# A change to a kernel

A Trainium2 kernel in Tile. Each change is traced through the code before it is run; then its result is given, and at the end why.

## The inputs

From the reference program:

~~~python
D_MODEL = 1024
BATCH = 1
SEQ = 1024
DEPTH = 1
GRID_W = 64
CTX_LEN = 256
D_SSM = D_MODEL // 2
SSM_GROUP_CH = 16
SSM_GROUPS = D_SSM // SSM_GROUP_CH
SSM_STATE = 64
D_POOL = D_MODEL // 2
POOL_WINDOWS = (2, 4, 8, 16)
POOL_GROUP_CH = D_POOL // len(POOL_WINDOWS)
FFN_HIDDEN = ((8 * D_MODEL // 3 + 255) // 256) * 256
RMS_EPS = 1e-6
DT_MIN = 1e-3
DT_MAX = 1e-1
kernel_name = "hybrid_s5_pool_prefix_dit_block"
_drawn_inputs = setup_inputs
def setup_inputs(seed: int = 0) -> dict:
    key = jax.random.key(seed)
    ks = jax.random.split(key, 28)
    f32 = jnp.float32
    def nrm(k, shape, scale):
        return jax.random.normal(k, shape, f32) * scale
    G, P, CH = SSM_GROUPS, SSM_STATE, SSM_GROUP_CH
    n_idx = jnp.arange(P, dtype=f32)
    return {
        "x": nrm(ks[0], (BATCH, SEQ, D_MODEL), 1.0),
        "c": nrm(ks[1], (BATCH, D_MODEL), 1.0),
        "ctx": nrm(ks[2], (BATCH, CTX_LEN, D_MODEL), 1.0),
        "c_ctx": nrm(ks[3], (D_MODEL,), 1.0),
        "w_mod": nrm(ks[4], (DEPTH, D_MODEL, 6 * D_MODEL), 0.5 * D_MODEL ** -0.5),
        "b_mod": nrm(ks[5], (DEPTH, 6 * D_MODEL), 0.01),
        "norm1_g": 1.0 + nrm(ks[6], (DEPTH, D_MODEL), 0.05),
        "norm2_g": 1.0 + nrm(ks[7], (DEPTH, D_MODEL), 0.05),
        "w_in": nrm(ks[8], (DEPTH, D_MODEL, D_SSM + D_POOL + 2 * D_MODEL), D_MODEL ** -0.5),
        "s5_a_re": -0.5 + nrm(ks[9], (DEPTH, 2, G, P), 0.01),
        "s5_a_im": math.pi * n_idx + nrm(ks[10], (DEPTH, 2, G, P), 0.01),
        "s5_log_dt": jax.random.uniform(ks[11], (DEPTH, 2, G), f32, math.log(DT_MIN), math.log(DT_MAX)),
        "s5_b_re": nrm(ks[12], (DEPTH, 2, G, P, CH), (2 * CH) ** -0.5),
        "s5_b_im": nrm(ks[13], (DEPTH, 2, G, P, CH), (2 * CH) ** -0.5),
        "s5_c_re": nrm(ks[14], (DEPTH, 2, G, CH, P), (2 * P) ** -0.5),
        "s5_c_im": nrm(ks[15], (DEPTH, 2, G, CH, P), (2 * P) ** -0.5),
        "s5_d": nrm(ks[16], (DEPTH, D_SSM), 0.5),
        "w_glu": nrm(ks[17], (DEPTH, D_SSM, D_SSM), D_SSM ** -0.5),
        "b_glu": nrm(ks[18], (DEPTH, D_SSM), 0.01),
        "pool_w": nrm(ks[19], (DEPTH, len(POOL_WINDOWS), POOL_GROUP_CH, POOL_GROUP_CH), POOL_GROUP_CH ** -0.5),
        "pool_scale": 1.0 + nrm(ks[20], (DEPTH, D_POOL), 0.1),
        "w_branch_a": nrm(ks[21], (DEPTH, D_SSM, D_MODEL), D_SSM ** -0.5),
        "w_branch_b": nrm(ks[22], (DEPTH, D_POOL, D_MODEL), D_POOL ** -0.5),
        "w_out": nrm(ks[23], (DEPTH, D_MODEL, D_MODEL), D_MODEL ** -0.5),
        "w_ffn_in": nrm(ks[24], (DEPTH, D_MODEL, 2 * FFN_HIDDEN), D_MODEL ** -0.5),
        "w_ffn_out": nrm(ks[25], (DEPTH, FFN_HIDDEN, D_MODEL), FFN_HIDDEN ** -0.5),
        "final_norm_g": 1.0 + nrm(ks[26], (D_MODEL,), 0.05),
    }
def setup_inputs(seed=0):
    import zlib
    import numpy as np
    out = dict(_drawn_inputs(seed))
    spreads = {}
    factors = {'ctx': 64.0,
     'c_ctx': 64.0,
     'b_mod': 5.765,
     'norm1_g': 6.41,
     'norm2_g': 3.575,
     's5_a_re': 64.0,
     's5_a_im': 64.0,
     's5_log_dt': 64.0,
     's5_b_re': 64.0,
     's5_b_im': 64.0,
     's5_c_re': 64.0,
     's5_c_im': 64.0,
     'w_glu': 8.0,
     'b_glu': 64.0,
     'pool_scale': 3.741}
    for name, (base, spread) in spreads.items():
        noise = np.random.default_rng([zlib.crc32(name.encode()), seed]).standard_normal(out[name].shape)
        drawn = base * np.exp(spread * noise) if base else spread * noise
        out[name] = __import__('jax').numpy.asarray(drawn.astype(out[name].dtype))
    for name, factor in factors.items():
        out[name] = (out[name] * factor).astype(out[name].dtype)
    return out
~~~

## The kernel

This version passes the check below. Parts that the changes do not touch are left out, as marked.

~~~python
import math
from collections import deque
from contextlib import ExitStack
import numpy as np
import concourse.bass as bass
import concourse.tile as tile
from concourse import mybir
from concourse.masks import make_identity
F32 = mybir.dt.float32
F32R = mybir.dt.float32r
I32 = mybir.dt.int32
AF = mybir.ActivationFunctionType
OP = mybir.AluOpType
# ... lines 14 to 19 left out
def half_pi_parts():
    parts, rest = [], math.pi / 2
    for _ in range(4):
        e = math.floor(math.log2(abs(rest)))
        q = 2.0 ** (e - 9)
        p = round(rest / q) * q
        parts.append(p)
        rest -= p
# ... lines 28 to 34 left out
class Weights:
# ... lines 36 to 55 left out
    def prep(self):
# ... lines 57 to 69 left out
        nc.scalar.activation(hi, src, AF.Copy)
# ... lines 71 to 82 left out
class Kernel:
# ... lines 84 to 90 left out
    def pool(self, name, side="left", bufs=1, space=None):
        kw = {"space": space} if space is not None else {"side": side, "reuse_waits": "tile"}
        return self.tc.tile_pool(name=name, bufs=bufs, **kw)
    def tmp(self):
        return self.const.tile([128, 512], F32, name="tmp", bufs=3)
    def raw(self):
        return self.wp.tile([128, 2048], F32, name="raw", bufs=2)
    def wt(self):
        return self.wp.tile([128, 1024], F32R, name="wt", bufs=5)
# ... lines 100 to 109 left out
    def rstd(self, pool, ss, n, tag, bufs=1):
        nc = self.nc
        new = lambda x: pool.tile([128, n], F32, name=tag + x, bufs=bufs)
        v, w, y, t = new("v"), new("w"), new("y"), new("t")
        nc.vector.tensor_scalar(v, ss, 1.0 / D, EPS, op0=OP.mult, op1=OP.add)
        nc.vector.tensor_scalar(w, ss, -0.5 / D, -0.5 * EPS, op0=OP.mult, op1=OP.add)
        nc.vector.tensor_scalar(y.bitcast(I32), v.bitcast(I32), -0.5, 1597463007.0,
                                op0=OP.mult, op1=OP.add)
        for _ in range(3):
            if n == 1:
                nc.vector.scalar_tensor_tensor(t, y, w, y, op0=OP.mult, op1=OP.mult)
            else:
                nc.vector.tensor_tensor(t, y, y, op=OP.mult)
                nc.vector.tensor_tensor(t, t, w, op=OP.mult)
            nc.vector.scalar_tensor_tensor(y, t, 1.5, y, op0=OP.add, op1=OP.mult)
        return y
# ... lines 126 to 130 left out
    def run(self):
# ... lines 132 to 134 left out
        self.ps = es.enter_context(self.pool("ps", bufs=8, space=bass.MemoryType.PSUM))
# ... lines 136 to 193 left out
        self.bp = es.enter_context(self.pool("bpool", side="right"))
# ... lines 195 to 224 left out
        at = 0
# ... lines 226 to 231 left out
    def constants(self):
        nc, const = self.nc, self.const
        self.ident = const.tile([128, 128], F32, name="ident")
        make_identity(nc, self.ident)
# ... lines 236 to 244 left out
    def warm_up(self):
        nc = self.nc
        p = self.psum()
        for i in range(12):
            nc.tensor.matmul(p[:, :128], self.ident, self.ident, start=True, stop=True)
        nc.scalar.activation(self.cols[:, 0:1], self.sgn, AF.Silu)
    def columns(self, i):
        nc, rows = self.nc, self.rows[i]
        n, at = rows.shape[0], (0, 16, 72)[i]
        p = self.psum()
        nc.tensor.transpose(p[:, :n], rows, self.ident[:n, :n])
# ... lines 256 to 261 left out
        if i == 2:
            nc.tensor.transpose(p[:16, 96:128], self.drow, self.ident[:32, :32])
# ... lines 264 to 278 left out
    def modulate(self, p, w, m, z, dst):
        nc = self.nc
        tmp = self.tmp()
        nc.scalar.activation(tmp[:, :w], p[:, :w], AF.Identity, scale=m[:, 2 + z:3 + z], bias=m[:, z:z + 1])
        nc.vector.tensor_copy(dst[0], tmp[:, :w])
        nc.gpsimd.tensor_tensor(dst[1], tmp[:, :w], dst[0].bitcast(F32), op=OP.subtract)
    def startup(self, hs):
# ... lines 286 to 295 left out
        def load_mod_part(kp, s, k0=0, n=8):
            if k0 == 0:
                wm[kp, s] = (ep.tile([128, 8, 256], F32, name=f"wm{kp}{s}") if kp < 2 else
                             sp.tile([128, 8, 256], F32, name="wm", bufs=2))
# ... lines 300 to 306 left out
        def load_slab(k):
            w = sp.tile([128, 384], F32, name="slab", bufs=3)
            nc.sync.dma_start(w, self.w_in[0, k * 128:k * 128 + 128, 512:896])
            slab_raw[k] = w
        def split_slab(k):
            t = self.wt()
            hi, lo = t[:, 0:384], t[:, 384:768]
            nc.scalar.activation(hi, slab_raw[k], AF.Copy)
# ... lines 315 to 320 left out
        def scales(t0, n):
            r = self.rstd(sp, ss[:, t0:t0 + n], n, f"r{t0}")
# ... lines 323 to 326 left out
        def mod_rows(kp):
            rows[kp] = sp.tile([2, 2, 256], F32, name="mrow", bufs=2)
            p = self.psum()
            for s in range(2):
                for k in range(8):
                    nc.tensor.matmul(p[:2, s * 256:s * 256 + 256], self.cols[:, k:k + 9:8], wm[kp, s][:, k],
                                     start=(k == 0 and s == 0), stop=(k == 7), skip_group_check=True)
            nc.vector.tensor_copy(rows[kp].rearrange("z s m -> z (s m)"), p[:2])
        def mod_cols(kts):
            p = self.psum()
            for kt in kts:
                for s in range(2):
                    c = (kt % 2) * 128
                    nc.tensor.transpose(p[:, (kt % 2) * 4 + 2 * s:(kt % 2) * 4 + 2 * s + 2],
                                        rows[kt // 2][:, s, c:c + 128], self.ident[:2, :2])
            for kt in kts:
                m, o = self.mods[:, kt], (kt % 2) * 4
                nc.vector.tensor_scalar(m[:, 0:2], p[:, o:o + 2], self.cols[:, 16 + kt:17 + kt], None, op0=OP.add)
                nc.vector.tensor_scalar(m[:, 2:4], p[:, o + 2:o + 4], self.cols[:, 24 + kt:25 + kt],
                                        self.cols[:, 64 + kt:65 + kt], op0=OP.add, op1=OP.mult)
        def trans(kt, hh):
            p = self.psum()
            for i in range(4):
                nc.tensor.transpose(p[:, i * 128:i * 128 + 128], x3[:, 4 * hh + i, kt * 128:kt * 128 + 128], self.ident)
            dst = [a[:, kt, hh * 512:hh * 512 + 512] for a in self.h]
            self.modulate(p, 512, self.mods[:, kt], 0, dst)
        def mm(kt, q):
            wh, wl = slabs[kt]
            a = tuple(x[:, kt, q * 512:q * 512 + 512] for x in self.h)
            for j in range(3):
                c = slice(j * 128, j * 128 + 128)
                self.mm3([self.ub[j][q]], wh[:, c], wl[:, c], [a], kt == 0, kt == 7)
# ... lines 359 to 404 left out
        trans(0, 0)
        trans(1, 0)
        squares(7)
        scales(4, 4)
        trans(2, 0)
# ... lines 410 to 417 left out
        trans(3, 0)
# ... lines 419 to 421 left out
        trans(0, 1)
        self.drain(6)
        mm(2, 0)
        trans(1, 1)
        self.drain(6)
        mm(3, 0)
        trans(2, 1)
# ... lines 429 to 431 left out
        trans(3, 1)
# ... lines 433 to 435 left out
        trans(4, 0)
# ... lines 437 to 440 left out
        trans(4, 1)
# ... lines 442 to 444 left out
        trans(5, 0)
# ... lines 446 to 451 left out
        trans(5, 1)
# ... lines 453 to 455 left out
        trans(6, 0)
        trans(6, 1)
# ... lines 458 to 462 left out
        trans(7, 0)
        trans(7, 1)
# ... lines 465 to 479 left out
    def scale_ctx(self, sp):
# ... lines 481 to 487 left out
        r = self.rstd(sp, ss[:, 0], 2, "rc")
        for t in range(2):
            nc.vector.tensor_scalar(self.xc[:, t], self.xc[:, t], r[:, t:t + 1], None, op0=OP.mult)
    def input_proj(self):
# ... lines 492 to 515 left out
        for kt in range(8):
            if kt == 2:
                self.mm_ub(7, 0)
            if kt == 5:
# ... lines 520 to 523 left out
            for t in range(2):
                nc.tensor.transpose(p[:, t * 128:t * 128 + 128], self.xc[:, t, kt * 128:kt * 128 + 128], self.ident)
            self.modulate(p, 256, self.mods[:, kt], 1, [b[:, kt] for b in hc])
            if kt >= 5:
# ... lines 528 to 539 left out
        for m in range(4):
            ps = self.proj(hc, side)
            ut = ut if m == 0 else new_ut()
            for q in range(2):
                nc.scalar.activation(ut[:, 4 - 4 * q:8 - 4 * q, 0:128][:, ::-1],
                                     ps[q].rearrange("p (t n) -> p t n", t=4), AF.Copy)
            nc.scalar.activation(ut[:, :, 128:160][:, ::-1], ps[2][:, :256].rearrange("p (t n) -> p t n", t=8), AF.Copy)
# ... lines 547 to 563 left out
    def pool_diff(self, ep, j):
# ... lines 565 to 568 left out
        up = ep.tile([128, 80, 16], F32, name="up", bufs=2)
# ... lines 570 to 576 left out
        while True:
            a, b = (1, 0) if width == 2 else (width // 4, width // 4)
            s = ep.tile([128, 80, 16], F32, name="s", bufs=3)
# ... lines 580 to 589 left out
        dn = ep.tile([128, 80, 16], F32, name="s", bufs=3)[:, 0:64].rearrange("p (t i) b -> p t i b", t=8)
# ... lines 591 to 603 left out
    def s5_trans_a(self):
        nc, par = self.nc, self.bpar
        p = self.psum()
        for i in range(3):
            nc.tensor.transpose(p[:, i * 64:i * 64 + 64], self.nat[:, i].rearrange("q s p -> q (s p)"),
                                self.ident[:64, :64])
# ... lines 610 to 626 left out
    def s5_trans_b(self, kind, hf):
# ... lines 628 to 630 left out
        for c in range(8):
            nc.tensor.transpose(p[:, c * 64:c * 64 + 64], self.nats[kind][hf * 8 + c], self.ident[:64, :64])
        v = p.rearrange("p (c q) -> p q c", c=8)
        if kind == "c":
            nc.scalar.activation(own, v, AF.Copy, scale=self.nsgn)
        else:
            nc.scalar.activation(own, v, AF.Copy)
        nc.scalar.activation(exc[0:64], v[64:128], AF.Copy)
        nc.scalar.activation(exc[64:128], v[0:64], AF.Copy)
# ... lines 640 to 650 left out
    def s5_discretize_a(self):
# ... lines 652 to 666 left out
        def ts(a, s1, op0, s2=None, op1=None, o=None):
            o = new() if o is None else o
            if op1 is None:
                V.tensor_scalar(o, a, s1, None, op0=op0)
            else:
                V.tensor_scalar(o, a, s1, s2, op0=op0, op1=op1)
# ... lines 673 to 697 left out
        are, aim, ldt = (self.aparam[:, i] for i in range(3))
# ... lines 699 to 786 left out
    def build_e(self, sp):
        nc = self.nc
        sh = [128, 4, 16, 8]
        before = None
        for i in range(17):
# ... lines 792 to 803 left out
            if before:
                e, dst = before
                p = self.psum()
                for g in range(4):
                    nc.tensor.transpose(p[:, g * 128:g * 128 + 128], e[:, g].rearrange("p c t -> p (c t)"), self.ident)
                et = sp.tile([128, 960], F32, name="out", bufs=2)[:, :512]
                nc.scalar.activation(et, p, AF.Copy)
# ... lines 811 to 814 left out
    def ef_tiles(self, sp):
        return sp.tile([128, 576], F32, name="ef", bufs=4), sp.tile([128, 576], F32, name="eft", bufs=2)
    def build_f(self, sp):
        nc = self.nc
        sh = [128, 4, 9, 16]
        before, ends = None, None
        kb = {}
        def end(u):
            dg = sp.tile([16, 16, 4], F32, name="dg")
            nc.vector.tensor_tensor(dg, self.ident[:16, :16, None].to_broadcast([16, 16, 4]),
# ... lines 825 to 829 left out
        for i in range(18):
            u, d = i // 2, 1 - i % 2
            if i < 16:
                if d == 1:
                    kb[u] = sp.tile([128, 960], F32, name="out", bufs=2)[:16].rearrange("c (n g) -> c n g", g=4)
# ... lines 835 to 847 left out
            if before:
# ... lines 849 to 853 left out
                for g in range(4):
                    nc.tensor.matmul(p[:16, g * 128:g * 128 + 128], self.own_exc["b"][:, 0][:, bd * 32 + bu * 4 + g],
                                     f[:, g, bd:bd + 8].rearrange("p s c -> p (s c)"),
                                     start=True, stop=True, skip_group_check=True)
                v = p[:16].rearrange("p (g n) -> p n g", g=4)
                if bd == 1:
                    nc.scalar.activation(kb[bu][:, 0:128], v, AF.Copy)
                else:
                    nc.scalar.activation(kb[bu][:, 128:240], v[:, 16:128], AF.Copy)
# ... lines 863 to 866 left out
    def chunk_states(self, es):
# ... lines 868 to 871 left out
        def load_u(m, q=nc.sync):
            U[m] = ep.tile([128, 8, 160], F32, name="U", bufs=3)
            q.dma_start(U[m], self.uT[m].rearrange("(g c) t n -> (c t) g n", g=8))
        def load_e(m, d, q=nc.sync):
            ET[m, d] = ep.tile([128, 8, 128], F32, name="ET", bufs=4)
# ... lines 877 to 887 left out
        for m in range(4):
            for d in range(2):
                for g0, n in ((0, 3), (3, 3), (6, 2)):
                    p = self.psum()
                    for i in range(n):
                        nc.tensor.matmul(p[:, i * 160:i * 160 + 160], ET[m, d][:, g0 + i], U[m][:, g0 + i],
                                         start=True, stop=True, skip_group_check=True)
                    pv = p[:, :n * 160].rearrange("p (g n) -> p g n", g=n)
                    v = V[d][:, 1 - d:9 - d, m * 8 + g0:m * 8 + g0 + n].rearrange("p i g b -> p g i b")
                    nc.scalar.activation(v[:, :, :, 0:16], pv[:, :, 0:128].rearrange("p g (i b) -> p g i b", b=16),
                                         AF.Copy)
                    nc.scalar.activation(v[:, :, :, 16:20], pv[:, :, 128:160].rearrange("p g (i b) -> p g i b", b=4),
                                         AF.Copy)
# ... lines 901 to 905 left out
    def scan_steps(self):
# ... lines 907 to 919 left out
        def swap(d, src, n):
            A.activation(sw[d][0:64, :, :n], src[64:128], AF.Copy)
            A.activation(sw[d][64:128, :, :n], src[0:64], AF.Copy)
# ... lines 923 to 935 left out
        X = work[:, 0:4].rearrange("p (z i) (s q) -> p z (i s) q", z=2, q=64)
        tot = [V[0][:, 8], V[1][:, 0]]
        for lo, first, n in ((16, 0, 4), (0, 4, 15)):
# ... lines 939 to 942 left out
            A.activation(X[0:64, 1, first:first + n], X[64:128, 0, first:first + n], AF.Copy)
            A.activation(X[64:128, 1, first:first + n], X[0:64, 0, first:first + n], AF.Copy)
# ... lines 945 to 955 left out
        for d in range(2):
            x, xs = (X[:, z, 3:19, d * 32:d * 32 + 32].rearrange("p b g -> p g b") for z in range(2))
            A.activation(T[d], x if d == 0 else x[:, :, ::-1], AF.Copy)
            Ts.append(xs if d == 0 else xs[:, :, ::-1])
# ... lines 960 to 972 left out
    def f_loads(self, fp, m):
        nc = self.nc
        Fw = fp.tile([128, 2, 8, 128], F32, name="Fw", bufs=2)
        nc.sync.dma_start(Fw, self.Fd[m])
        M = fp.tile([128, 2, 128, 4], F32, name="M", bufs=2)
        nc.sync.dma_start(M.rearrange("p u n g -> p (u n g)"), self.Md[m].rearrange("c t u w -> (c t) (u w)"))
        U = fp.tile([128, 8, 128], F32, name="U2", bufs=2)
        nc.sync.dma_start(U, self.uT[m].rearrange("(g c) t n -> (c t) g n", g=8)[:, :, 0:128])
        return Fw, M, U
    def f_phase(self, fp, m, loads):
# ... lines 983 to 985 left out
        for hf in range(2):
            p = self.psum()
            for i in range(4):
                g = hf * 4 + i
                o = p[:, i * 128:i * 128 + 128]
                nc.tensor.matmul(o, M[:, hf, :, i], U[:, g], start=True, stop=False, skip_group_check=True)
                for d in range(2):
                    nc.tensor.matmul(o, Fw[:, d, g], self.V[d][:, d:d + 8, m * 8 + g, 0:16],
                                     start=False, stop=(d == 1), skip_group_check=True)
# ... lines 995 to 999 left out
    def at1(self, dt=F32R):
        return self.ap1.tile([128, 512], dt, name="a1", bufs=36)
    def at2(self, dt=F32R):
        return self.ap2.tile([128, 512], dt, name="a2", bufs=32)
    def ld(self, src=None):
        t = self.bp.tile([128, 512], F32, name="ld", bufs=7)
# ... lines 1006 to 1008 left out
    def split_a(self, src, new, eng=None, sub=None):
        hi, lo = new(), new()
        if eng:
            eng.tensor_copy(hi, src)
        else:
            self.nc.scalar.activation(hi, src, AF.Copy)
        (sub or self.nc.gpsimd).tensor_tensor(lo, src, hi.bitcast(F32), op=OP.subtract)
        return hi, lo
    def mod_sections(self, todo, work=None, sums=None):
        nc = self.nc
        w, acc, at = {}, {}, [0]
# ... lines 1020 to 1026 left out
        def finish(h):
# ... lines 1028 to 1032 left out
            for j in range(4):
                nc.tensor.matmul(p[:, j:j + 1], a[:, j * 128:j * 128 + 128], self.ones[:, 0:1],
                                 start=(j == 0), stop=True, skip_group_check=True)
# ... lines 1036 to 1046 left out
        def steps():
            for i in range(ahead):
                load(i)
            for i in range(n):
# ... lines 1051 to 1053 left out
                if k == 0:
                    a = self.at1(F32) if work is None else sums[:, h]
# ... lines 1056 to 1068 left out
    def late_gates(self):
# ... lines 1070 to 1072 left out
        def tiles():
# ... lines 1074 to 1079 left out
            for i, (kind, j, q, _) in enumerate(srcs):
                if i + 3 < len(srcs):
                    got.append(self.ld(srcs[i + 3][3]))
                (ds if kind == "d" else ys).setdefault(j, []).append(
                    self.split_a(got[i], self.at1, nc.vector, nc.vector if i % 2 else None))
                yield
        def pool_mm(j):
# ... lines 1087 to 1089 left out
            for q in range(2):
                t = self.tmp()
                nc.vector.tensor_scalar(t, ps[q], self.cols[:, 80 + j:81 + j], None, op0=OP.mult)
                row.append(self.split_a(t, self.at1, nc.vector))
            self.yb.append(row)
        tiles = tiles()
# ... lines 1096 to 1111 left out
    def branch(self, acts, left, side=None):
        wh, wl = self.W8.take(min(2, left))
        ps = [self.psum() for _ in range(2)]
        for k in range(4):
            self.mm3(ps, wh[:, k], wl[:, k], acts[k], k == 0, k == 3)
            if side:
                next(side, None)
        return ps
    def branches(self):
        nc = self.nc
        ya = []
        for m in range(4):
            ps = self.branch(self.ys, 2, self.sections)
            if m == 3:
                self.flush_sections()
            ts = []
            for q in range(2):
                t, u = self.ld(), self.ld()
                nc.scalar.activation(t, ps[q], AF.Sigmoid, bias=self.cols[:, 84 + m:85 + m])
                hi, lo = self.ys[m][q]
                nc.vector.tensor_tensor(u, hi.bitcast(F32), lo.bitcast(F32), op=OP.add)
                nc.vector.tensor_tensor(t, t, u, op=OP.mult)
                ts.append(t)
            ya.append([self.split_a(t, self.at2, nc.vector) for t in ts])
        self.g1row = self.row(self.gd[0], "g1row")
        merged = []
        def load_gates(m):
            return [[self.ld(self.sigd[c][m][:, q * 512:q * 512 + 512]) for q in range(2)] for c in "ba"]
        g = load_gates(0)
        for m in range(8):
            pb = self.branch(self.yb, 15 - 2 * m)
            gb, ga = g
            for q in range(2):
                nc.vector.tensor_tensor(gb[q], pb[q], gb[q], op=OP.mult)
            pa = self.branch(ya, 14 - 2 * m)
            if m + 1 < 8:
                g = load_gates(m + 1)
            for q in range(2):
                nc.vector.tensor_tensor(ga[q], pa[q], ga[q], op=OP.mult)
            for q in range(2):
                nc.vector.tensor_tensor(ga[q], ga[q], gb[q], op=OP.add)
            merged.append([self.split_a(ga[q], self.at2 if m < 4 else self.at1) for q in range(2)])
            if m >= 5:
                self.out_weights(m - 5, 0)
        return merged
    def out_weights(self, k, q):
        w = self.ld(self.w_out[0, k * 128:k * 128 + 128, q * 512:q * 512 + 512])
        self.nc.vector.tensor_tensor(w, w, self.g1row[:, q * 512:q * 512 + 512], op=OP.mult)
        self.W[k, q] = self.split_a(w, self.at1 if q == 0 else self.at2)
    def out_proj(self, merged):
        nc, W = self.nc, self.W
        def mm(p, k, t, q):
            s = slice((t % 4) * 128, (t % 4) * 128 + 128)
            mh, ml = (a[:, s] for a in merged[k][t // 4])
            wh, wl = W[k, q]
            nc.tensor.matmul(p, mh, wh, start=(k == 0), stop=False)
            nc.tensor.matmul(p, mh, wl, start=False, stop=False)
            nc.tensor.matmul(p, ml, wh, start=False, stop=(k == 7))
        x1 = [[None, None] for _ in range(8)]
        xl = {}
        def load_x(t, q):
            src = bass.AP(tensor=self.x.tensor, offset=self.x.offset + t * D + q * 512,
                          ap=[[8 * D, 8], [64 * D, 16], [1, 512]])
            xl[t, q] = self.ld(src)
        def evac(p, t, q):
            x1[t][q] = self.at1(F32)
            nc.vector.tensor_tensor(x1[t][q], p, xl.pop((t, q)), op=OP.add)
        ps = [self.psum() for _ in range(8)]
        for k in range(8):
            if k + 3 < 8:
                self.out_weights(k + 3, 0)
            self.out_weights(k, 1)
            if k >= 6:
                load_x(2 * k - 12, 0)
                load_x(2 * k - 11, 0)
            for t in range(8):
                mm(ps[t], k, t, 0)
                if k == 7:
                    if t + 4 < 8:
                        load_x(t + 4, 0)
# ... lines 1192 to 1212 stand in the diff
        self.W8.prep()
        for t in range(8):
            p = self.psum()
            for k in range(8):
                mm(p, k, t, 1)
            if t + 2 < 8:
# ... lines 1219 to 1227 stand in the diff
        for q in range(2):
            nc.scalar.activation(self.tmp(), xt[q], AF.Square, accum_out=ss[:, q:q + 1])
        s1 = bp.tile([128, 1], F32, name=tag + "s1", bufs=2)
        nc.vector.tensor_tensor(s1, ss[:, 0:1], ss[:, 1:2], op=OP.add)
        return self.rstd(bp, s1, 1, tag, 2)
    def ffn(self, x1, h2, trans1):
        nc = self.nc
        hid, wo = {}, {}
        w_out = self.w_ffn_out[0]
        def load_wo(m):
            for q in range(2):
                wo[m, q] = self.ld(w_out[m * 128:m * 128 + 128, q * 512:q * 512 + 512])
        def split_wo(m):
            for q in range(2):
                w = wo[m, q]
                nc.vector.tensor_tensor(w, w, self.g2row[:, q * 512:q * 512 + 512], op=OP.mult)
                wo[m, q] = self.split_a(w, self.at1 if m % 2 == 0 else self.at2)
        def mms(ps, w, qs):
            for k in range(8):
                self.mm3([ps[q] for q in qs], w[0][:, k], w[1][:, k], [h2[k][q] for q in qs], k == 0, k == 7)
        def evac(m, pg, pu, qs):
            ts = [self.tmp() for _ in qs]
            for t, q in zip(ts, qs):
                nc.scalar.activation(t, pg[q], AF.Silu)
            for t, q in zip(ts, qs):
                nc.vector.tensor_tensor(t, t, pu[q], op=OP.mult)
            for t, q in zip(ts, qs):
                hid[m, q] = self.split_a(t, self.at2)
        def part_a(m, sides=()):
            todo = [m - 1, m] if m % 2 and m > 1 else [0, 1] if m == 2 else []
            for i in todo[:1]:
                load_wo(i)
            pg = [self.psum() for _ in range(2)]
            mms(pg, self.W8.take(), (0, 1))
            for side in sides[:1]:
                side()
            for i in todo[:1]:
                split_wo(i)
            for i in todo[1:]:
                load_wo(i)
            pu = [self.psum() for _ in range(2)]
            mms(pu, self.W8.take(), (0, 1))
            for side in sides[1:]:
                side()
            for i in todo[1:]:
                split_wo(i)
            evac(m, pg, pu, (0, 1))
        def part_a_halves(m, between):
            wg = self.W8.take()
            wu = self.W8.take(0)
            for q in range(2):
                pg, pu = {q: self.psum()}, {q: self.psum()}
                mms(pg, wg, (q,))
                if q == 1:
                    self.W8.prep()
                mms(pu, wu, (q,))
                evac(m, pg, pu, (q,))
                if q == 0:
                    between()
        def mm_b(p, m, t, q, first, last):
            ah, al = (a[:, (t % 4) * 128:(t % 4) * 128 + 128] for a in hid[m, t // 4])
            wh, wl = wo[m, q]
            nc.tensor.matmul(p, ah, wh, start=first, stop=False)
            nc.tensor.matmul(p, ah, wl, start=False, stop=False)
            nc.tensor.matmul(p, al, wh, start=False, stop=last)
        def part_b(ms, done=None):
            for t in range(8):
                for q in range(2):
                    p = self.psum()
                    for m in ms:
                        mm_b(p, m, t, q, m == ms[0], m == ms[-1])
                    nc.vector.tensor_tensor(x1[t][q], x1[t][q], p, op=OP.add)
                if done:
                    done(t)
        sections = self.mod_sections((5,))
        def between():
            trans1()
            for _ in range(8):
                next(sections, None)
        def rest():
            for _ in sections:
                pass
        def flush():
            self.flush_sections()
            self.g2row = self.row(self.gd[1], "g2row")
        part_a_halves(0, between)
        self.fin = self.row(self.final_norm_g, "g1row")
        for b in range(NB - 1):
            part_a(2 * b + 1, (rest, flush) if b == 0 else ())
# ... lines 1317 to 1324 left out
        part_b(range(2 * NB - 4, 2 * NB), lambda t: self.finish(x1[t], t))
    def finish(self, xt, t):
        nc = self.nc
        r = self.row_rstd(xt, "f")
# ... lines 1329 to 1357 left out
~~~

## The check

Each version is built for the chip and then run in the instruction-level simulator with its race detector on. The run must end, and the outputs must be finite and agree with the reference within bounds. A version can fail by a data race, a semaphore race, a deadlock, NaN or inf, wrong values, a read of memory that it has not written, or a refusal by the build. The simulator fills memory that was never written with NaN and refuses most reads of bytes that still belong to an earlier tile. Tile gives a tile its slot at its first write; tiles of one tag take their slots in the order in which the code first writes them, while other ready work may be reordered; a deadlock over slots is found when the kernel is built. The race detector takes semaphore waits and drains, with what follows from them, as order. Queue order serves between TensorE's matmuls and transposes, except in the row-tile case below; on another engine it does not order a compute instruction's write after an earlier compute instruction's read, whatever the distance. It also counts as data races, when nothing orders them, two engines on one PSUM bank and 32-partition quadrant, reads included; two matmuls from different row tiles of one tiling mode into one bank and quadrant; and two Pool instructions in which different Q7 cores both read or both write the same 16 partitions, the cores being counted from each operand's start partition. A wait on an engine's compute instruction covers its earlier compute instructions. Most reads of SBUF or PSUM bytes last written under another tensor's name are refused, padding included.

## Change 1, to the kernel above

~~~diff
--- before.py
+++ after.py
@@ -1192,21 +1192,22 @@
                     evac(ps[t], t, 0)
         h2 = [[None, None] for _ in range(8)]
         sh2, sc2 = self.section[3], self.section[4]
-        diag = {}
+        rs, xs = {}, {}
         def norm(t):
-            r = self.row_rstd(x1[t], "n")
-            diag[t] = self.bp.tile([128, 128], F32, name="diag", bufs=6)
-            nc.vector.tensor_scalar(diag[t], self.ident, r, None, op0=OP.mult)
-        def trans(hh):
-            for kt in range(8):
+            rs[t] = self.row_rstd(x1[t], "n")
+        def scale(hh, q):
+            for t in range(4 * hh, 4 * hh + 4):
+                xs[t] = self.at1(F32)
+                nc.scalar.activation(xs[t], x1[t][q], AF.Copy, scale=rs[t])
+        def trans(hh, q):
+            for kt in range(4 * q, 4 * q + 4):
                 p = self.psum()
                 for i in range(4):
-                    t = hh * 4 + i
-                    nc.tensor.matmul(p[:, i * 128:i * 128 + 128], x1[t][kt // 4][:, (kt % 4) * 128:(kt % 4) * 128 + 128],
-                                     diag[t], start=True, stop=True, skip_group_check=True)
+                    nc.tensor.transpose(p[:, i * 128:i * 128 + 128],
+                                        xs[hh * 4 + i][:, (kt % 4) * 128:(kt % 4) * 128 + 128], self.ident)
                 tm = self.tmp()
                 nc.vector.tensor_scalar(tm, p, sc2[:, kt:kt + 1], sh2[:, kt:kt + 1], op0=OP.mult, op1=OP.add)
-                h2[kt][hh] = self.split_a(tm, self.at2 if kt < 4 else self.at1)
+                h2[kt][hh] = self.split_a(tm, self.at2 if kt < 4 else self.at1, None, nc.vector if kt % 2 else None)
         load_x(0, 1)
         load_x(1, 1)
         self.W8.prep()
@@ -1219,9 +1220,18 @@
                 load_x(t + 2, 1)
             evac(p, t, 1)
             norm(t)
+            if t == 4:
+                scale(0, 0)
             if t == 5:
-                trans(0)
-        return x1, h2, lambda: trans(1)
+                trans(0, 0)
+                scale(0, 1)
+            if t == 6:
+                trans(0, 1)
+        def rest():
+            for q in range(2):
+                scale(1, q)
+                trans(1, q)
+        return x1, h2, rest
     def row_rstd(self, xt, tag):
         nc, bp = self.nc, self.bp
         ss = bp.tile([128, 2], F32, name=tag + "ss", bufs=2)
~~~

### Trace

1. The diff, hunk by hunk.
- Hunk 1a: the dict `diag` and its tag "diag" (`bufs=6`, pool `bp`) go. `norm(t)` now only keeps `rs[t] = self.row_rstd(x1[t], "n")`, a [128, 1] tile of tag "ny".
- Hunk 1b: new `scale(hh, q)` writes four tiles `xs[t] = self.at1(F32)` (tag "a1", `bufs=36`) on ScalarE, with `scale=rs[t]`.
- Hunk 1c: `trans(hh, q)` covers four `kt`, transposes `xs` with `self.ident` into one PSUM tile each, and sends the subtraction of `split_a` to VectorE for odd `kt`.
- Hunk 2: the calls move to t = 4, 5, 6 and to `rest()`, which `ffn` runs as `trans1()`.

2. Slots of the tile that `rs[t]` names. `row_rstd` ends in `return self.rstd(bp, s1, 1, tag, 2)`. In `rstd`, `new = lambda x: pool.tile([128, n], F32, name=tag + x, bufs=bufs)`, and `y` is returned. So every `rs[t]` has tag "ny" with two slots. Its first write is `nc.vector.tensor_scalar(y.bitcast(I32), v.bitcast(I32), ...)`. Tiles of one tag are first written in code order: rs[0], rs[1], up to rs[7]. rs[t+2] needs a slot, so at most two of them live at once.

3. Readers of `rs[t]` before and after. Before, the only outside reader was `tensor_scalar(diag[t], self.ident, r, ...)` inside `norm(t)`, so each y was released at once and the long life was carried by "diag" with six slots. That block and its release are gone. Now the readers are in `scale`:
- rs[0..3]: `scale(0, 0)` at t = 4 and `scale(0, 1)` at t = 5.
- rs[4..7]: `scale(1, 0)` and `scale(1, 1)` in `rest()`.
In code order rs[0] to rs[5] are all written before the last read of rs[0]: six live tiles against two slots. Does reordering of ready work save this? That needs the second read of rs[0] to run before rs[2] is written.

4. What the second read of rs[0] waits on. It is `nc.scalar.activation(xs[t], x1[t][q], AF.Copy, scale=rs[t])` with t = 0, q = 1. Its inputs x1[0][1] and rs[0] are ready early. Its output is a new tile of tag "a1", and this instruction is that tile's first write. The first writes of tag "a1" in code order, from the loop over t:
- t = 0..4: x1[0][1] ... x1[4][1], from `x1[t][q] = self.at1(F32)` in `evac`.
- t = 4: xs[0], xs[1], xs[2], xs[3] of `scale(0, 0)`, called A0..A3 here.
- t = 5: x1[5][1]; `trans(0, 0)` has kt 0..3 and uses `self.at2`; then xs[0..3] of `scale(0, 1)`, called B0..B3.
B0 is first written after A3, and so after A2, because they share the tag.

5. Closing the loop.
- A2's write reads rs[2].
- rs[2] needs an "ny" slot. The two are held by rs[0] and rs[1], which were first written before it.
- rs[0] is released after B0's write, rs[1] after B1's write.
- B0 and B1 come after A2 in the first-write order of "a1".
So A2 waits on rs[2], rs[2] on B0 or B1, and both on A2. Does a free slot in "a1" break it? It does not: the wait is one of order within the tag, not of count. The cycle holds on every schedule, and a deadlock over slots is found when the kernel is built.

6. The second half has the same shape. `rest()` runs `scale(1, 0)`, `trans(1, 0)`, `scale(1, 1)`. rs[4] and rs[5] would hold both slots until the q = 1 copies, which follow xs[6] of q = 0 in tag "a1", and that copy reads rs[6]. It is a second cycle, behind the first.

7. Count of "a1" slots, at `scale(0, 0)`. Printed holders: merged[4..7], 4 × 2 × 2 = 16 tiles from `self.at2 if m < 4 else self.at1`, read by `mm(p, k, t, 1)`. The q = 0 halves of these (8 tiles) are last read at t = 3, since `merged[k][t // 4]`. W[k, 0] is done after the first pass. x1[.][0] is 8, x1[0..4][1] is 5, A0..A3 is 4. The sum is 8 + 8 + 5 + 4 = 25. At t = 5 add x1[5][1] and B0..B3: at most 30. `mod_sections` can take more through `self.at1(F32) if work is None`; some of its lines are left out. At t = 6, `trans(0, 1)` adds 8 tiles for kt 4..7 with A released: 8 + 8 + 7 + 4 + 8 = 35 of 36. This is tight, and the printed holders fit.

8. Indices and values. With q = 0, kt = 0..3 reads columns 0..511 of xs, which hold x1[t][0]; with q = 1, kt = 4..7 and `kt % 4` read x1[t][1]. This equals the old `x1[t][kt // 4]`. `xs[t]` is rebound by `scale(0, 1)` only after `trans(0, 0)` has been traced, and `trans(0, 1)` at t = 6 picks up B0..B3. The old matmul gave x1ᵀ·diag(r), element x1[j, c]·r[j]; the new path scales row j by r[j] and transposes, the same value. h2[0..7][0] is complete at t = 6, before `part_a_halves` reads it, and h2[.][1] is filled by `trans1()` in `between()` before q = 1.

9. Legality of new operands. A Copy with a [128, 1] scale operand: the Trainium skill, "ScalarE: Activation LUTs", states that scale and bias may be per-partition pointer operands, and `rs[t]` is fp32 in SBUF. The transposes take fp32 SBUF input and write fp32 [128, 128] at columns 0, 128, 256, 384 of one bank; the Trainium skill, "PSUM — Partial Sum Buffer", cites four packed transposes in a bank as fine because nothing accumulates. All 512 columns are written before `tensor_scalar(tm, p, ...)` reads them. `(sub or self.nc.gpsimd).tensor_tensor(lo, src, hi.bitcast(F32), ...)` on VectorE has two SBUF inputs, both starting at partition 0, so the quadrant hang does not apply.

10. Neighbours on the engines. On ScalarE the new copies sit among the `AF.Square` activations, which read x1 and write `tmp`, and the `hi` copies. xs is written by ScalarE and read by TensorE, `hi` by ScalarE and read by VectorE; each is a tracked tile dependency for which Tile emits the wait. No semaphore is written by hand. Space shrinks by the six diag slots, 3072 bytes per partition.

11. Weighing. Values, shapes and operands check out, and the "a1" count fits by one on the printed lines. The fault that is certain is the cycle of step 5: two "ny" slots held by rs[0] and rs[1] until copies that the order of tag "a1" places behind a copy needing rs[2]. The forecast is a deadlock over slots, reported at build, before any simulated instruction runs.

Verdict before the run: it deadlocks (chance of passing: 4 in 100).

### Result

The version deadlocked.

~~~text
DeadlockException: Deadlock detected!
Tile ld_5738 (needed by I-5739, InstDMACopy from kernel.py::1026) is waiting for a slot of tag 'ld' (without tag= or offset=, a tile's tag is its name) of pool 'bpool' (bufs=7); all of that tag's slots are held by ld_5155, ld_5204, ld_5253, ld_5302, ld_5359, ld_5734, ld_5736.
Tile ny_5217 (needed by I-5221, InstTensorScalarPtr from kernel.py::116) is waiting for a slot of tag 'ny' (without tag= or offset=, a tile's tag is its name) of pool 'bpool' (bufs=2); all of that tag's slots are held by ny_5119, ny_5168.
If the tiles on a line above must be live at the same time, raise bufs= for their tag or give some of them another tag.
  line 1363, in kernel: with _tile.TileContext(nc, schedule_with_timeline_sim=True) as tc:
~~~

## Trying a fix

Step 5 found it: ny_5217, third in tag "ny" (`bufs=2`), waits on ny_5119 and ny_5168, which are rs[0] and rs[1]. The full "ld" line is likely a consequence. The repair must give each `rs[t]` a long-lived slot, as "diag" did.

~~~diff
--- before.py
+++ after.py
@@ -1195,5 +1195,7 @@
         rs, xs = {}, {}
         def norm(t):
-            rs[t] = self.row_rstd(x1[t], "n")
+            r = self.row_rstd(x1[t], "n")
+            rs[t] = self.bp.tile([128, 1], F32, name="nkeep", bufs=8)
+            nc.vector.tensor_copy(rs[t], r)
         def scale(hh, q):
             for t in range(4 * hh, 4 * hh + 4):
~~~

Each "ny" tile is now released by the copy inside its own `norm`, and eight slots hold all eight scales, so neither half closes a cycle. The new slots need far less space than the removed "diag". The risk is tag "a1": in `rest()`, x1 16, h2[4..7] 16 and the last four xs fill 36 of 36 once the first four are released. Only a left-out holder would break that. Chance of passing: 86 in 100.

The patched version passed the check.

The run confirms that keeping each scale in its own "nkeep" slot lets the build finish and the values agree; the patched version was not run on a chip. The patch cures the fault and keeps the whole change. It costs eight small VectorE copies and eight [128, 1] slots. The word "must" in the try is too strict: making both copies of a tile right after its `norm` would also free its "ny" slot, though it would hold more "a1" tiles at once; that is untested here. A separate tag per `t` in the call of `row_rstd` would be another place to mend, untested here.

## Why change 1 failed

The rule is Tile's: a tile takes its slot at its first write, and tiles of one tag are first written in code order. A tile that is read after later tiles of its tag are written needs a slot for that whole span. In the passing kernel `diag[t]` (`bufs=6`) read `r` inside `norm(t)`, so the two "ny" slots came free in each trip.

On a chip. The build stops while the instructions are being ordered, so no program exists and nothing reaches a chip.

The trace in hindsight. Steps 2 to 5 decided it.

Step 11 is false in "fits by one": step 7 stopped at t = 6, with 35. The same count in `rest()` gives 16 x1, 8 h2, 4 xs and 8 more h2, 36 of 36, once the first four xs are released. The run of the patched version shows that "a1" suffices. Step 7 also rested on left-out lines of `mod_sections`.

The second cycle of step 6 is absent from the patched version, because all eight scales have slots of their own. The trace did not foresee the "ld" line. That line likely follows from the stall, with the loads of `load_x(3, 1)` to `load_x(7, 1)` as five of its seven holders. It suggests that `evac(p, 3, 1)` had not run, earlier than the cycle of step 5 requires; the message does not say why.

To carry over. When a change moves the reader of a helper's returned tile out of the loop trip that made it, count the tiles of that tag written before the last read of the first one and compare with the `bufs` inside the helper. A larger count can deadlock where that last read must also wait for one of the later tiles, as B0 does here through the order of tag "a1", or stands behind such a wait in an engine order fixed by `tc.manual_schedule`; where nothing holds the read back, it can run early and free the slot. A deleted intermediate with many slots, such as `diag`, passes its long life on to its source.
